# A change to a kernel

A Trainium2 kernel in Tile. Each change is traced through the code before it is run; then its result is given, and at the end why.

## The inputs

From the reference program:

~~~python
D_MODEL = 1024
BATCH = 1
SEQ = 256
DEPTH = 2
DEC_BATCH = 8
DEC_SEQ = 1
PAST_LEN = 256
PAGE_SIZE = 128
N_A_LAYERS = DEPTH // 2
N_B_LAYERS = DEPTH - N_A_LAYERS
S5_GROUP = 16
S5_GROUPS = D_MODEL // S5_GROUP
S5_STATE = 64
DT_MIN = 1e-3
DT_MAX = 1e-1
D_FF = 4 * D_MODEL
HEAD_DIM = 64
N_Q_HEADS = D_MODEL // HEAD_DIM
N_KV_HEADS = 4
Q_PER_KV = N_Q_HEADS // N_KV_HEADS
N_BRANCH = 3
CMP_BLOCK = 32
SEL_BLOCK = 64
N_SEL = 16
WINDOW = 512
CMP_HIDDEN = 4 * HEAD_DIM
Q_BLOCK = 64
ROPE_THETA = 10000.0
RMS_EPS = 1e-6
FORCE_SCORE = 1e3
kernel_name = 's5_nsa_yoco_decoder_step'
~~~

The reference program's inputs, by name, type and shape:

~~~text
x_prompt: float32 [1, 256, 1024]
x_sample: float32 [8, 1, 1024]
cache_cmp_kv: float32 [20, 128, 2, 4, 64]
cache_slc_kv: float32 [20, 128, 2, 4, 64]
cache_win_kv: float32 [8, 256, 2, 4, 64]
state_s5: float32 [1, 8, 64, 64, 2]
page_table: int32 [8, 2]
norm_mix: float32 [2, 1024]
norm_mlp: float32 [2, 1024]
w_up: float32 [2, 1024, 4096]
w_down: float32 [2, 4096, 1024]
s5_a_re: float32 [1, 64, 64]
s5_a_im: float32 [1, 64, 64]
s5_log_dt: float32 [1, 64]
s5_b_re: float32 [1, 64, 64, 16]
s5_b_im: float32 [1, 64, 64, 16]
s5_c_re: float32 [1, 64, 16, 64]
s5_c_im: float32 [1, 64, 16, 64]
s5_d: float32 [1, 1024]
s5_w_glu: float32 [1, 1024, 2048]
kv_norm: float32 [1024]
w_kv: float32 [1024, 1536]
k_norm: float32 [3, 64]
cmp_pos: float32 [2, 32, 64]
cmp_w1: float32 [2, 2048, 256]
cmp_w2: float32 [2, 256, 64]
nsa_w_in: float32 [1, 1024, 1072]
q_norm: float32 [1, 64]
nsa_w_o: float32 [1, 1024, 1024]
~~~

## The kernel

This version passes the check below. Parts that the changes do not touch are left out, as marked.

~~~python
import math
from contextlib import ExitStack
import numpy as np
import concourse.bass as bass
import concourse.tile as tile
from concourse import mybir
from concourse.masks import make_identity
NEG = -1e30
def _rope_tab(pos):
    f = np.power(np.float32(10000.0), -np.arange(32, dtype=np.float32) / np.float32(32)).astype(np.float32)
    a = np.asarray(pos, np.float32)[:, None] * f[None]
    c, s = np.cos(a), np.sin(a)
    return np.concatenate([c, c], 1), np.concatenate([-s, s], 1)
def shape_constants():
# ... lines 15 to 57 left out
    return np.ascontiguousarray(np.concatenate(list(d.values()), 1).astype(np.float32)), off
# ... lines 59 to 73 left out
NT = 264
# ... lines 75 to 79 left out
def exp_acc(nc, pool, out, x, shape):
    V = nc.vector
    t, k, r, q = (pool.tile(shape, F32, tag=f"ex{i}", name=f"ex{i}") for i in range(4))
    s2 = pool.tile(shape, I32, tag="ex4", name="ex4")
# ... lines 84 to 86 left out
    V.tensor_scalar(s2, t.bitcast(I32), 23, None, ALU.logical_shift_left)
# ... lines 88 to 92 left out
    V.scalar_tensor_tensor(out, q, 1.0, s2.bitcast(F32), ALU.add, ALU.mult)
def rsqrt_steps(nc, pool, out, v, shape, bufs=None):
    V = nc.vector
# ... lines 96 to 118 left out
F = dict(a=2, c=8, g=1, d=5, e=4)
def s5_stage(K, filler):
    nc, A, O = K.nc, K.A, K.O
    ident, ps = K.ident, K.ps
    V, S, G = nc.vector, nc.scalar, nc.gpsimd
# ... lines 124 to 126 left out
        return K.e8.tile(shape, dt, tag="e8", name=name)
# ... lines 128 to 233 left out
    pm = ps("tr")
# ... lines 235 to 237 left out
            for b in range(2):
                nc.tensor.matmul(pm[:, 0:73], sameT, sq[:, h, q, b], start=(h + q + b == 0), stop=(h + q + b == 9))
    E, ET, e3 = [None, None], [None, None], [None, None]
    for h in range(2):
        TT(Bl[:, h], Bl[:, h], gB[:, h].unsqueeze(1).to_broadcast([128, 2, 16, 16]), ALU.mult)
    def big(shape):
        n = int(np.prod(shape[1:]))
        return tp.tile([128, 2048], F32, tag="big", name="big")[:, 0:n]
    def powers_in(h):
        E[h] = e8([128, 2, 16, 4, 16], f"E{h}")
        e3[h] = p.tile([128, 2, 16, 16], F32, tag="e3", name="e3")
        cb = lambda x: x.unsqueeze(3).to_broadcast([128, 2, 16, 16])
        TT(e3[h], Bl[:, h], cb(ZR[:, h]), ALU.mult)
        w = big([128, 2, 16, 16]).rearrange("p (r s c) -> p r s c", r=2, c=16)
        TT(w, Bl[:, h, ::-1], cb(ZQ[:, h]), ALU.mult)
        TT(e3[h], e3[h], w, ALU.add)
        S.activation(E[h][:, :, :, 3], e3[h], AF.Copy)
        kb = lambda x: x[:, 1:4, h].unsqueeze(4).to_broadcast([128, 3, 2, 16, 16])
        o = E[h][:, :, :, 2::-1].rearrange("p r s t c -> p t r s c")
        TT(o, e3[h].unsqueeze(1).to_broadcast([128, 3, 2, 16, 16]), kb(PR), ALU.mult)
        w = big([128, 3, 2, 16, 16]).rearrange("p (k r s c) -> p k r s c", k=3, r=2, c=16)
        TT(w, e3[h][:, ::-1].unsqueeze(1).to_broadcast([128, 3, 2, 16, 16]), kb(CQ), ALU.mult)
        TT(o, o, w, ALU.add)
    def bbar_block(h):
        for b in range(2):
            hs = slice(64 * b, 64 * b + 64)
            S.activation(Bb[hs, :, :, 16 * b:16 * b + 16], e3[h][hs], AF.Copy)
    def transpose_in(h):
        ET[h] = e8([128, 8, 2, 128], f"ET{h}")
        ETf = ET[h].rearrange("p q r x -> p (q r) x")
        for i in range(0, 16, 4):
            pt = ps("tr")
            for j in range(4):
                q, ri = (i + j) // 2, (i + j) % 2
                nc.tensor.transpose(pt[:, 128 * j:128 * j + 128],
                                    E[h][:, ri, 2 * q:2 * q + 2].rearrange("p a t c -> p (a t c)"), ident)
            S.activation(ETf[:, i:i + 4], pt[:, 0:512].rearrange("p (n x) -> p n x", x=128), AF.Copy)
    St = [None, None]
    bu = p.tile([128, 2, 2, 16, 8], F32, tag="m2b", name="bu")
    def chunk_in(h):
        St[h] = e8([128, 2, 16, 73], f"St{h}")
        for ri in range(2):
# ... lines 280 to 286 stand in the diff
                    o = 146 * q + 73 * ri
                    for b in range(2):
                        for a in range(2):
                            nc.tensor.matmul(pt[a][64 * b:64 * b + 64, o:o + 73],
                                             ET[h][64 * a:64 * a + 64, qq, ri, 64 * b:64 * b + 64],
                                             U[64 * a:64 * a + 64, h, qq, b], start=True, stop=True)
            for a in range(2):
                pv_ = pt[a][:, 0:146 * n].rearrange("p (q r n) -> p r q n", r=2, n=73)
                sl = slice(2 * q0 + a, 2 * (q0 + n), 2)
                S.activation(St[h][:, :, sl, 8:73], pv_[:, :, :, 8:73], AF.Copy)
                S.activation(bu[:, h, :, sl], pv_[:, :, :, 0:8], AF.Copy)
    Fc = [None, None]
    def powers_out(h):
        Fc[h] = e8([128, 4, 2, 16, 16], f"Fc{h}")
        sh = [128, 4, 2, 16, 16]
        kb = lambda x: x[:, 1:5, h].unsqueeze(4).to_broadcast(sh)
        TT(Fc[h], Cl[:, h].unsqueeze(1).to_broadcast(sh), kb(PR), ALU.mult)
        w = big(sh).rearrange("p (k r s c) -> p k r s c", k=4, r=2, c=16)
        TT(w, Cl[:, h, ::-1].unsqueeze(1).to_broadcast(sh), kb(PQ), ALU.mult)
        TT(Fc[h], Fc[h], w, ALU.add)
    def expand(h):
        for b in range(2):
            hs = slice(64 * b, 64 * b + 64)
            S.activation(Fb[hs, :, :, :, 16 * b:16 * b + 16].rearrange("p k r s c -> p (k r s) c"),
                         Fc[h][hs].rearrange("p k r s c -> p (k r s) c"), AF.Copy)
    Kb = [None, None]
    dgn = sm.tile([128, 8], F32, name="dgn")
    dsk = sm.tile([128, 8, 16], F32, name="dsk")
    def kernels(h):
        Kb[h] = e8([128, 4, 4, 128], f"Kb{h}")
        zero(Kb[h].rearrange("p f d x -> p (f d x)"), 2048)
        pt = ps("mm")
        for f4 in range(4):
            o = 64 * f4
            for qd in range(4):
                sl = 4 * f4 + qd
                rows = slice(32 * qd, 32 * qd + 32)
                for ri in range(2):
                    nc.tensor.matmul(pt[rows, o + 16:o + 64], Bb[:, ri, sl], Fc[h][:, 0:3, ri, sl],
                                     start=(ri == 0), stop=(ri == 1))
                for ri in range(2):
                    nc.tensor.matmul(pt[rows, o:o + 16], Bb[:, ri, sl], Cl[:, h, ri, sl], start=(ri == 0), stop=False)
# ... lines 329 to 376 left out
    def conv(ft, py):
        for d in range(4):
            nc.tensor.matmul(py[:, 8 + 64 * d if d else 0:NT], Kb[ft // 4][:, ft % 4, d],
                             xh[:, ft, 8 if d else 0:NT - 64 * d], start=(d == 0), stop=False)
    def from_states(ft, py, eng):
        for t in range(4):
            for ri in range(2):
                for qd in range(4):
                    sl = 4 * (ft % 4) + qd
                    c0 = 8 if t else 0
                    nc.tensor.matmul(py[32 * qd:32 * qd + 32, c0 + 64 * t:72 + 64 * t], Fb[:, t, ri, sl],
                                     St[ft // 4][:, ri, sl, c0:72], start=False, stop=(t == 3 and ri == 1))
        ge = tp.tile([128, NT], F32, tag="ge", name="ge", bufs=2)
        S.activation(ge, py[:, 0:NT], AF.Gelu_apprx_tanh)
        S.activation(yh[0][:, ft], ge, AF.Copy)
        eng.tensor_tensor(yl[0][:, ft], ge, yh[0][:, ft].bitcast(F32), ALU.subtract)
# ... lines 393 to 408 left out
    chunk_in(1)
    pr = ps("tr")
    for t in range(4):
        lhs = etau[:, t:t + 1].to_broadcast([128, 128])
        for o, c, n in ((0, 16, 56), (56, 9, 7), (63, 72, 1)):
            nc.tensor.matmul(pr[:, 8 + 64 * t + o:8 + 64 * t + o + n], lhs, rB[:, c:c + n], start=True, stop=True)
        if t == 3:
            nc.tensor.matmul(pr[:, 0:8], lhs, rB[:, 0:8], start=True, stop=True)
    rb = sm.tile([128, NT], F32, name="rb")
    S.activation(rb, pr[:, 0:NT], AF.Copy)
    powers_out(0)
    TT(dgn, K.vec[:, 0:8], K.vec[:, 40:48], ALU.mult)
    TT(dsk, selq.unsqueeze(1).to_broadcast([128, 8, 16]), dgn.unsqueeze(2).to_broadcast([128, 8, 16]), ALU.mult)
    expand(0)
    scan_tables()
    kernels(0)
    bbar_block(1)
    xh = e8([128, 8, NT], "xhat")
    def xhat(h):
        f = slice(4 * h, 4 * h + 4)
        TT(xh[:, f], xp[:, f], rb.unsqueeze(1).to_broadcast([128, 4, NT]), ALU.mult)
    up(0)
    xhat(0)
    carry(0)
    filler(F["c"])
    yh[0], yl[0] = e8([128, 8, NT], "gh", F32R), e8([128, 8, NT], "gl", F32R)
    down(0, 0, 16)
    powers_out(1)
    filler(F["g"])
    pys = {}
    for ft in range(3):
        pys[ft] = ps("mm")
        conv(ft, pys[ft])
    for ft in range(4):
        if ft == 3:
            pys[ft] = ps("mm")
            conv(ft, pys[ft])
        from_states(ft, pys[ft], G)
    xhat(1)
    expand(1)
    kernels(1)
    up(1)
# ... lines 451 to 457 stand in the diff
        down(1, 8 * i, 8)
        for ft in (4 + 2 * i, 5 + 2 * i):
            from_states(ft, pys[ft], V)
    sn = p.tile([128, 2, 2, 16, 8], F32, tag="e3", name="sn")
    fin = sm.tile([128, 2, 2, 16], F32, name="fin")
    fw = sm.tile([128, 2, 16], F32, name="fw")
    for h in range(2):
        b_ = tp.tile([128, 2, 16, 8], F32, tag="sb", name="sb", bufs=1)
        m = lambda t: t[:, 1, h].unsqueeze(3).to_broadcast([128, 2, 16, 8])
        G.tensor_tensor(sn[:, h], st[:, h], m(PR), ALU.mult)
        G.tensor_tensor(b_, st[:, h, ::-1], m(PQ), ALU.mult)
        G.tensor_tensor(sn[:, h], sn[:, h], b_, ALU.add)
        G.tensor_tensor(sn[:, h, 0], sn[:, h, 0], bu[:, h, 0], ALU.add)
        G.tensor_tensor(sn[:, h, 1], sn[:, h, 1], bu[:, h, 1], ALU.subtract)
        c = St[h][:, :, :, 71]
        G.tensor_tensor(fin[:, h], c, SR[:, 1, h], ALU.mult)
        G.tensor_tensor(fw, c[:, ::-1], SQ[:, 1, h], ALU.mult)
        G.tensor_tensor(fin[:, h], fin[:, h], fw, ALU.add)
        G.tensor_tensor(fin[:, h], fin[:, h], St[h][:, :, :, 72], ALU.add)
        G.tensor_scalar(fin[:, h, 1], fin[:, h, 1], -1.0, None, ALU.mult)
    nc.sync.dma_start(O["s5_sample"], sn)
    nc.sync.dma_start(O["s5_prompt"], fin)
    filler(1000)
    return yh[0], yl[0]
def wload(K, src):
    raw = K.wr.tile([128, 8, 128], F32, tag="raw", name="raw")
    K.nc.sync.dma_start(raw, src)
    return raw
def wsplit(K, raw, n=8, parts=None):
    nc = K.nc
    for c in range(0, n, 4):
        h = K.wh.tile([128, 4, 128], F32R, tag="wh", name="wh")
        l = K.wh.tile([128, 4, 128], F32R, tag="wl", name="wl")
        for cols, src in parts or [(slice(0, 128), raw)]:
            nc.scalar.activation(h[:, :, cols], src[:, c:c + 4], AF.Copy)
            nc.vector.tensor_tensor(l[:, :, cols], src[:, c:c + 4], h[:, :, cols].bitcast(F32), ALU.subtract)
        for k in range(4):
            yield c + k, h[:, k], l[:, k]
def mm3(nc, out, wh, wl, xh, xl, start, stop):
    nc.tensor.matmul(out, wh, xh, start=start, stop=False)
    nc.tensor.matmul(out, wh, xl, start=False, stop=False)
    nc.tensor.matmul(out, wl, xh, start=False, stop=stop)
def split_x(K, src, h, l, g=None):
# ... lines 501 to 507 left out
class Norm:
    def __init__(self, K):
        self.K = K
# ... lines 511 to 513 left out
        nc, K = self.K.nc, self.K
# ... lines 515 to 521 left out
    def meansq(self):
        nc, K = self.K.nc, self.K
        pt = K.ps("tr")
# ... lines 525 to 528 left out
def glu(K, gh, gl, xp, x, on_tile):
    nc = K.nc
    wv = K.A["s5_w_glu"]
    for m in range(8):
        pts = []
        for i in (1, 0):
            raw = wload(K, wv[i, m])
            pt = K.ps("mm")
            pts.append(pt)
# ... lines 538 to 543 left out
        nc.vector.tensor_tensor(z, pts[1][:, 0:NT], sg, ALU.mult)
# ... lines 545 to 549 left out
def mlp(K, layer, xh, xl, norm, x, on_tile, side):
# ... lines 551 to 554 left out
    for m in range(32):
        raw = wload(K, wu[m])
        pt = K.ps("mm")
# ... lines 558 to 568 left out
    for m in range(8):
        pt = K.ps("mm")
# ... lines 571 to 583 left out
PO = 'po'
NEG = -1e30
NPOOL = 20
def e8(K, shape, name, dt=F32):
    return K.e8.tile(shape, dt, tag="e8", name=name)
# ... lines 589 to 591 left out
    K.w2 = c.tile([128, 4, 64], F32, name="w2")
    nc.scalar.dma_start(K.w2, K.A["cmp_w2"].rearrange("(x p) e -> p x e", p=128))
    K.gk = c.tile([128, 4, 64], F32, name="gk")
    nc.scalar.dma_start(K.gk.rearrange("p a d -> p (a d)"), K.A["gains"].broadcast_to((128, 256)))
def comp_setup(K):
# ... lines 597 to 599 left out
    K.ccT = c.tile([128, 2, 64], F32, name="ccT")
    rope_tables(K, K.ccT[:, 0], K.ccT[:, 1], K.cst("ccC"), K.cst("ccS"), 0)
    K.bias = c.tile([128, 4], F32, name="cbias")
    K.vcs = c.tile([128, 2, 64], F32, name="vcs")
    K.kcT = c.tile([128, 2, 64], F32, name="kcT")
# ... lines 605 to 609 left out
    G.tensor_tensor(T2[:, 32:64], s[:, 32:64], g[:, 0:32], ALU.mult)
def comp_norm(K, pool, out, src, n):
    nc, V = K.nc, K.nc.vector
    sq = pool.tile([n, 64], F32, tag="cn", name="csq", bufs=3)
    ss = pool.tile([n, 1], F32, tag="cs1", name="css", bufs=2)
    nc.scalar.activation(sq, src, AF.Square, accum_out=ss)
    V.tensor_scalar(ss, ss, 1.0 / 64, EPS, ALU.mult, ALU.add)
    ri = pool.tile([n, 1], F32, tag="cs1", name="cri", bufs=2)
    rsqrt_bits(nc, pool, ri, ss, [n, 1])
    y = pool.tile([n, 64], F32, tag="cn", name="cy", bufs=3)
    t = pool.tile([n, 64], F32, tag="cn", name="ct", bufs=3)
    V.tensor_tensor(y, src, K.ccT[0:n, 0], ALU.mult)
    V.tensor_tensor(t.rearrange("p (a b) -> p a b", a=2), src.rearrange("p (a b) -> p a b", a=2)[:, ::-1],
                    K.ccT[0:n, 1].rearrange("p (a b) -> p a b", a=2), ALU.mult)
    V.tensor_tensor(y, y, t, ALU.add)
    V.tensor_scalar(out, y, ri[:, 0:1], None, ALU.mult)
def sample_compress(K):
    nc = K.nc
    S, V, G = nc.scalar, nc.vector, nc.gpsimd
    pt = K.cp.tile([1, 16], I32, name="ptab")
    nc.sync.dma_start(pt, K.A["page_table"])
    K.pages = [nc.sync.value_load(pt[0:1, i:i + 1], min_val=0, max_val=NPOOL - 1) for i in range(16)]
    w1v = K.A["cmp_w1"]
    def load(s, hf):
        blk = K.fil.tile([128, 17, 8, 16], F32, tag="blk", name="blk", bufs=2)
        f = lambda t: t.rearrange("p l x -> p (l x)")
        for pg in range(16):
            nc.sync.dma_start(f(blk[:, pg]), K.A["cache_cmp"][s, hf, bass.ds(K.pages[pg], 1)].rearrange("o p x -> (o p) x"))
        nc.sync.dma_start(f(blk[:, 16]), K.A["cmp_pos"][s, hf])
        return blk
    def load_w(s, lc):
        w = K.wr.tile([128, 4, 256], F32, tag="raw", name="w1")
        nc.sync.dma_start(w, w1v[s][:, 4 * lc:4 * lc + 4])
        return w
    order = [(s, hf) for s in range(2) for hf in range(2)]
    blk = {o: load(*o) for o in order[:2]}
    comp_loads(K)
    yield
    comp_setup(K)
    yield
    w = {}
    for s in range(2):
# ... lines 652 to 658 stand in the diff
                    ll = 4 * lc + l
                    nc.tensor.matmul(pts[hf][:, 0:272], w[s, lc][:, l, 128 * hf:128 * hf + 128], blk[s, lc // 2][:, :, ll % 8],
                                     start=(ll == 0), stop=(ll == 15))
                if l == 1:
                    yield
            if s == 0 and lc % 2:
                blk[1, lc // 2] = load(1, lc // 2)
            yield
        if s == 0:
            K.chid = e8(K, [128, 2, 2, 256], "chid")
        for hf in range(2):
            bi = K.bias[:, 2 * s + hf:2 * s + hf + 1]
            S.activation(bi, pts[hf][:, 256:257], AF.Copy)
            S.activation(K.chid[:, s, hf], pts[hf][:, 0:256], AF.Gelu_apprx_tanh, bias=bi)
def comp_tail(K):
    nc = K.nc
    for bh in range(2):
        pc = K.ps("fl")
        for s in range(2):
            for hf in range(2):
                nc.tensor.matmul(pc[:, 64 * s:64 * s + 64], K.chid[:, s, hf, 128 * bh:128 * bh + 128],
                                 K.w2[:, 2 * s + hf], start=(hf == 0), stop=(hf == 1))
        nc.vector.tensor_copy(K.vcs[:, bh], pc[:, 64:128])
        kc = K.ld.tile([128, 64], F32, tag="cn", name="kc", bufs=3)
        comp_norm(K, K.ld, kc, pc[:, 0:64], 128)
        pk = K.ps("fl")
        nc.tensor.transpose(pk[0:64, 0:128], kc, K.ident)
        for g in range(4):
            nc.scalar.activation(K.kcT[64 * (g % 2):64 * (g % 2) + 64, g // 2, 32 * bh:32 * bh + 32],
                         pk[0:64, 0:128].rearrange("d (x g) -> d g x", g=4)[:, g], AF.Copy)
        yield
def sample_keys(K):
    nc = K.nc
    S, V, G = nc.scalar, nc.vector, nc.gpsimd
    yield from comp_tail(K)
    K.KTs = [e8(K, [128, 2, 2, 522], f"KTs{i}") for i in range(4)]
    for b in range(8):
        kt = K.KTs[b // 2][:, b % 2]
        G.tensor_copy(kt[:, :, 0:8], K.kcT[:, :, 8 * b:8 * b + 8])
        for pg in range(2):
            nc.sync.dma_start(kt[:, :, 8 + 128 * pg:136 + 128 * pg], K.A["slc_kT"][bass.ds(K.pages[2 * b + pg], 1)]
                              .rearrange("o p g t -> (o p) g t"))
# ... lines 701 to 704 left out
    K.gvec = K.tb.tile([128, 4], F32, name="gvec")
    nc.scalar.dma_start(K.gvec, K.A["gain_cols"])
    nc.vector.tensor_scalar(K.gvec[:, 3:4], K.gvec[:, 3:4], 0.125, None, ALU.mult)
    K.triR = K.tb.tile([128, 128], F32R, name="triR")
    nc.vector.tensor_copy(K.triR, K.cst("tri"))
    K.identR = K.tb.tile([128, 128], F32R, name="identR")
    nc.vector.tensor_copy(K.identR, K.ident)
    K.T = {}
# ... lines 713 to 717 left out
        K.T[nm] = (t1, t2)
def kv_setup(K):
    at = K.at
    K.sK = at.tile([128, 12, 8], F32, name="sK")
    K.KTp = at.tile([128, 2, 2, 256], F32, name="KTp")
    K.Vp = at.tile([128, 2, 2, 256], F32, name="Vp")
    K.vnew = at.tile([8, 2, 256], F32, name="vnew")
    K.Qbd = at.tile([128, 8, 2, 32], F32, name="Qbd")
    K.nc.gpsimd.memset(K.Qbd, 0.0)
    K.kv, K.done = {}, {}
def token_scales(K, norm):
    nc, V = K.nc, K.nc.vector
    at, ak = K.at, K.ak
    vx = norm.meansq()
    pt = K.ps("tr")
# ... lines 733 to 739 left out
    K.rt = at.tile([128, 3], F32, name="rt")
    rsqrt_bits(nc, ak, K.rt, vt, [128, 3])
    K.et = at.tile([128, 2], F32, name="et")
    V.tensor_scalar(K.et, vt[:, 0:2], EPS, None, ALU.mult)
    K.es = at.tile([128, 8], F32, name="es")
    V.tensor_scalar(K.es, vx[:, 0:8], EPS, None, ALU.mult)
    pr = K.ps("tr")
# ... lines 747 to 750 left out
    K.rstd = at.tile([128, NT], F32, name="rstd")
    nc.scalar.activation(K.rstd, pr[:, 0:NT], AF.Copy)
def kv_dense(K, br, xh, xl, queue, side):
# ... lines 754 to 756 left out
    for j in range(4):
        raw = wload(K, wv[4 * br + j])
        pt = K.ps("mm")
# ... lines 760 to 762 left out
        K.done[br] = j + 1
        if br > 0 and j == 1:
            queue.append(kv_post(K, br))
# ... lines 766 to 770 left out
    pt = K.ps(tag)
# ... lines 772 to 777 left out
    pt = K.ps(tag)
# ... lines 779 to 783 left out
def kv_post(K, br):
    nc = K.nc
    S, V, G = nc.scalar, nc.vector, nc.gpsimd
# ... lines 787 to 792 left out
    pk = token_major(K, "tr", kv[:, 0:2])
# ... lines 794 to 796 left out
    feature_major(K, "tr", K.KTp[:, :, br - 1], tm[:, :, 0:256])
    while K.done[br] < 4:
        yield
    pv = token_major(K, "tr", kv[:, 2:4])
# ... lines 801 to 805 left out
    ps8 = K.ps("tr")
# ... lines 807 to 812 left out
    S, V, G = nc.scalar, nc.vector, nc.gpsimd
# ... lines 814 to 842 left out
    K.w1p = [e8(K, [128, 2, 4, 256], f"w1p{i}") for i in range(2)]
    for lc in range(4):
        K.nc.sync.dma_start(K.w1p[lc // 2][:, lc % 2], w1v[0][:, 4 * lc:4 * lc + 4])
def prompt_compress(K):
    nc = K.nc
    S, V, G = nc.scalar, nc.vector, nc.gpsimd
# ... lines 849 to 851 left out
    K.blkP = ak.tile([128, 2, 16, 32], F32, tag="QT", name="blkP", bufs=1)
# ... lines 853 to 856 left out
        pt = K.ps(PO)
# ... lines 858 to 876 left out
    pc = K.ps(PO)
    for s in range(2):
        for hf in range(2):
            nc.tensor.matmul(pc[0:32, 64 * s:64 * s + 64], hid[:, s, hf], K.w2[:, 2 * s + hf],
                             start=(hf == 0), stop=(hf == 1))
    vc = ak.tile([32, 64], F32, name="vcp")
    V.tensor_copy(vc, pc[0:32, 64:128])
    kc = ak.tile([32, 64], F32, tag="cn", name="kcp", bufs=3)
    comp_norm(K, ak, kc, pc[0:32, 0:64], 32)
    yield
    K.kcb = at.tile([128, 2, 16], F32, name="kcb")
# ... lines 888 to 897 left out
    K.vcm = at.tile([64, 2, 8, 64], F32, name="vcm")
# ... lines 899 to 902 left out
def gates(K, xh, xl):
    nc = K.nc
    S, V, G = nc.scalar, nc.vector, nc.gpsimd
# ... lines 906 to 908 left out
    pt = K.ps("mm")
# ... lines 910 to 915 left out
    K.gp = at.tile([128, 2, 16, 3], F32, name="gp")
    pg = K.ps("tr")
# ... lines 918 to 920 left out
    K.gs = at.tile([128, 2, 3], F32, name="gs")
    pg = K.ps("tr")
    for bh in range(2):
        lt = ak.tile([48, 4, 32], F32, tag="pct", name="glt", bufs=1)
        V.tensor_tensor(lt, g[:, 4 * bh:4 * bh + 4].unsqueeze(2).to_broadcast([48, 4, 32]),
                        K.cst("maskH")[0:48].unsqueeze(1).to_broadcast([48, 4, 32]), ALU.mult)
        nc.tensor.matmul(pg[:, 4 * bh:4 * bh + 3], lt.rearrange("p b h -> p (b h)"), K.cst("sel3")[0:48],
                         start=True, stop=True)
    S.activation(K.gs, pg[:, 0:8].rearrange("p (b x) -> p b x", b=2)[:, :, 0:3], AF.Copy)
def q_dense(K, xh, xl, gp, queue):
    nc = K.nc
    S, V, G = nc.scalar, nc.vector, nc.gpsimd
    wv = K.A["w_q"][gp]
    for rp in range(2):
        for r in range(2):
            raw = wload(K, wv[2 * rp + r])
            pt = K.ps("mm")
# ... lines 938 to 940 left out
            if r == 1:
                G.tensor_copy(K.sK[:, 4 + 4 * gp + 2 * rp:6 + 4 * gp + 2 * rp], K.qr[gp][:, 2 * rp:2 * rp + 2, 0:8])
                queue.append(q_post(K, gp, rp))
            yield
def q_post(K, gp, rp):
    tag = "mm" if gp else "tr"
# ... lines 947 to 952 left out
def prompt_attn(K, oh, ol, side):
    nc = K.nc
    S, V, G = nc.scalar, nc.vector, nc.gpsimd
    aa = K.aa
    pcts = {}
    def cmp_branch(gp):
        cS = aa.tile([128, 2, 8, 8], F32, tag="cS", name="cS", bufs=1)
        pcs = K.ps('po' if gp else PO)
        for qt in range(2):
            for r in range(4):
                o = 64 * qt + 16 * r
                nc.tensor.matmul(pcs[:, o:o + 16], K.QT[:, 4 * gp + r, 128 * qt:128 * qt + 128], K.kcb[:, gp],
                                 start=True, stop=True)
        V.tensor_tensor(cS, pcs[:, 0:128].rearrange("p (q h n) -> p q h n", q=2, h=8),
                        K.cst("cmask").rearrange("p (q n) -> p q n", q=2).unsqueeze(2).to_broadcast([128, 2, 8, 8]),
                        ALU.add)
        m = aa.tile([128, 2, 8], F32, tag="cm", name="cm", bufs=2)
        V.tensor_reduce(m, cS, AX.X, ALU.max)
        V.scalar_tensor_tensor(m, m, -1e29, m, ALU.is_gt, ALU.mult)
        V.tensor_tensor(cS, cS, m.unsqueeze(3).to_broadcast([128, 2, 8, 8]), ALU.subtract)
        S.activation(cS, cS, AF.Exp)
        dn = aa.tile([128, 2, 8], F32, tag="cd", name="cd", bufs=2)
        V.tensor_reduce(dn, cS, AX.X, ALU.add)
        V.tensor_scalar(dn, dn, 1e-30, None, ALU.max)
        V.reciprocal(dn, dn)
        gv = K.gp[:, :, 8 * gp:8 * gp + 8, 0].rearrange("p q (g r) -> p q r g", g=2)
        for qt in range(2):
            V.tensor_tensor(dn[:, qt].rearrange("p (r g) -> p r g", g=2), dn[:, qt].rearrange("p (r g) -> p r g", g=2),
                            gv[:, qt], ALU.mult)
        V.tensor_tensor(cS, cS, dn.unsqueeze(3).to_broadcast([128, 2, 8, 8]), ALU.mult)
        pt = K.ps('po' if gp else PO)
        for qt in range(2):
            nc.tensor.transpose(pt[0:64, 128 * qt:128 * qt + 128], cS[:, qt].rearrange("p h n -> p (h n)"), K.ident)
        pcts[gp] = aa.tile([64, 256], F32, tag="pct", name="pct", bufs=2)
        S.activation(pcts[gp], pt[0:64, 0:256], AF.Copy)
    def scores(gp, rp, u):
        pair = K.ps("s2")
        banks = [pair[:, 0:512], pair[:, 512:1024]]
# ... lines 991 to 1007 left out
    def softmax(gp, rp, u, banks):
# ... lines 1009 to 1011 left out
        for g2 in range(2):
# ... lines 1013 to 1017 left out
            V.tensor_reduce(nm, sv, AX.X, ALU.max, negate=True)
            for i in range(n):
                S.activation(P[:, i], sv[:, i], AF.Exp, bias=nm[:, i:i + 1], accum_out=den[:, i:i + 1])
            V.reciprocal(den, den)
            g = K.gp[:, 0, head:head + 2, 1:3] if u == 0 else K.gp[:, 1, head:head + 1, 1:3]
            dv = den.rearrange("p (h b) -> p h b", b=2)
            V.tensor_tensor(dv, dv, g, ALU.mult)
            if (u > 0, g2) in PDA:
                for i in range(n):
                    S.activation(P[:, i], P[:, i], AF.Copy, scale=den[:, i:i + 1])
            else:
                (G if (u > 0, g2) in PDP else V).tensor_tensor(P, P, den.unsqueeze(2).to_broadcast([128, n, L]), ALU.mult)
            out.append(P)
        return out
    def transposed(gp, rp, u, Ps, PTs):
        for g2 in range(2):
            pt = K.ps("tr")
            Pf = Ps[g2].rearrange("p n k -> p (n k)")
            for j in range(4):
                nc.tensor.transpose(pt[:, 128 * j:128 * j + 128], Pf[:, 128 * j:128 * j + 128], K.ident)
            if u == 0:
                for r2 in range(2):
                    S.activation(PTs[r2][:, g2, :, 0:128],
                                 pt[:, 256 * r2:256 * r2 + 256].rearrange("p (b k) -> p b k", b=2), AF.Copy)
            else:
                dst, src = PTs[u - 1][:, g2, :, 128:384], pt.rearrange("p (b k) -> p b k", b=2)
                if g2 in CPA:
                    S.activation(dst, src, AF.Copy)
                else:
                    V.tensor_copy(dst, src)
    def values(gp, r, PT):
        po = K.ps(PO)
        nc.tensor.matmul(po[:, 0:256], K.vcm[:, gp, 2 * r:2 * r + 2].rearrange("p a d -> p (a d)"), pcts[gp],
                         start=True, stop=False)
        for br in range(2):
            for kt in range(2):
                for g2 in range(2):
                    g = 2 * gp + g2
                    rhs = PT[:, g2, br, 0:256] if kt == 0 else PT[:, g2, br, 256:384]
                    nc.tensor.matmul(po[64 * g2:64 * g2 + 64, 128 * kt:256], K.Vp[:, kt, br, 64 * g:64 * g + 64], rhs,
                                     start=False, stop=(br == 1 and kt == 1))
        split_x(K, po[:, 0:256], oh[:, 4 * gp + r, 8:NT], ol[:, 4 * gp + r, 8:NT])
# ... lines 1060 to 1069 stand in the diff
            gp, rp, u = units[i - 2]
            if u == 0:
                PTs = [aa.tile([128, 2, 2, 384], F32, tag="PT", name="PT", bufs=3) for _ in range(2)]
            transposed(gp, rp, u, sm.pop(i - 2), PTs)
            if u > 0:
                values(gp, 2 * rp + u - 1, PTs[u - 1])
        side(i, cmp_branch)
def rsqrt_pool(nc, pool, out, v, shape):
    G = nc.gpsimd
    y = pool.tile(shape, F32, tag="rs0", name="rs0")
    a = pool.tile(shape, F32, tag="rs1", name="rs1")
    s = pool.tile(shape, I32, tag="rs2", name="rs2")
    nc.vector.tensor_scalar(s, v.bitcast(I32), 1, None, ALU.logical_shift_right)
    nc.vector.tensor_scalar(y.bitcast(I32), s, -1.0, float(0x5F3759DF), ALU.mult, ALU.add)
    for i in range(3):
        G.tensor_tensor(a, y, y, ALU.mult)
        G.tensor_tensor(a, a, v, ALU.mult)
        G.tensor_scalar(a, a, -0.5, 1.5, ALU.mult, ALU.add)
        G.tensor_tensor(out if i == 2 else y, a, y, ALU.mult)
def sample_qk(K):
    nc = K.nc
    S, V, G = nc.scalar, nc.vector, nc.gpsimd
    at, ak = K.at, K.aa
    f = lambda t: t.rearrange("p a b -> p (a b)")
    sq = ak.tile([128, 12, 8], F32, name="ssq")
    S.activation(f(sq), f(K.sK), AF.Square)
    pt = K.ps("mm")
    nc.tensor.matmul(pt[:, 0:96], K.cst("bone"), f(sq), start=True, stop=True)
    v = ak.tile([128, 4, 8, 4], F32, tag="pe", name="sv", bufs=1).rearrange("p a b c -> p (a b c)")[:, 0:96]
    V.tensor_tensor(v.rearrange("p (a b) -> p a b", b=8), pt[:, 0:96].rearrange("p (a b) -> p a b", b=8),
                    K.es.unsqueeze(1).to_broadcast([128, 12, 8]), ALU.add)
    ri = ak.tile([128, 96], F32, name="sri")
    if 1:
        rsqrt_pool(nc, ak, ri, v, [128, 96])
    else:
        rsqrt_bits(nc, ak, ri, v, [128, 96])
    V.tensor_tensor(f(sq), f(K.sK), ri, ALU.mult)
    for (a, b, gi) in ((0, 2, 1), (2, 4, 2), (4, 12, 3)):
        V.tensor_scalar(sq[:, a:b], sq[:, a:b], K.gvec[:, gi:gi + 1], None, ALU.mult)
    pt = K.ps("mm")
    nc.tensor.matmul(pt[:, 0:96], K.cst("rot"), f(sq), start=True, stop=True)
    sR = at.tile([128, 12, 8], F32, name="sR")
    cs = K.cst("cs256")
    V.tensor_scalar(f(sq), f(sq), cs[:, 0:1], None, ALU.mult)
    V.scalar_tensor_tensor(f(sR), pt[:, 0:96], cs[:, 1:2], f(sq), ALU.mult, ALU.add)
    for i in range(4):
        for br in range(2):
            G.tensor_copy(K.KTs[i][:, :, :, 264 + 257 * br].rearrange("p b g -> p g b"),
                          sR[:, 2 * br:2 * br + 2, 2 * i:2 * i + 2])
    nc.sync.dma_start(K.O["new_k"], sR[:, 0:4])
    nc.sync.dma_start(K.O["new_v"], K.vnew)
    for gp in range(2):
        for g2 in range(2):
            hs = slice(64 * g2, 64 * g2 + 64)
            c = 8 * gp + 4 * g2
            G.tensor_copy(K.Qbd[hs, :, gp, c:c + 4].rearrange("p b r -> p r b"), sR[hs, 4 + 4 * gp:8 + 4 * gp])
def load_values(K, bh):
    nc = K.nc
    t = [e8(K, [128, 4, 2, 256], f"vr{bh}{br}") for br in range(2)]
    for b4 in range(4):
        b = 4 * bh + b4
        for pg in range(2):
            nc.sync.dma_start(t[0][:, b4, pg], K.A["slc_v"][bass.ds(K.pages[2 * b + pg], 1)]
                              .rearrange("o t x -> (o t) x"))
        nc.sync.dma_start(t[1][:, b4], K.A["cache_win_kv"][b, :, 256:512].rearrange("(g t) x -> t g x", t=128))
    return t
def sample_attn(K, oh, ol):
    nc = K.nc
    S, V, G = nc.scalar, nc.vector, nc.gpsimd
    aa = K.aa
# ... lines 1140 to 1146 stand in the diff
                    b = 4 * bh + b4
                    nc.tensor.matmul(pp[32 * b4:32 * b4 + 32, 0:n], K.Qbd[:, b, gp],
                                     K.KTs[b // 2][:, b % 2, gp, o:o + n], start=(gp == 0), stop=(gp == 1))
        if bh == 0:
            vr[1] = load_values(K, 1)
        yield
        P = aa.tile([128, 522], F32, tag="sP", name="sP", bufs=1)
        m = aa.tile([128, 3], F32, tag="sm", name="sm", bufs=2)
        den = aa.tile([128, 3], F32, tag="sden", name="sden", bufs=2)
        segs = ((p1[:, 0:8], 0, 8), (p1[:, 8:265], 8, 265), (p2[:, 0:257], 265, 522))
        for i, (src, a, b) in enumerate(segs):
            V.tensor_reduce(m[:, i:i + 1], src, AX.X, ALU.max, negate=True)
        for i, (src, a, b) in enumerate(segs):
            S.activation(P[:, a:b], src, AF.Exp, bias=m[:, i:i + 1], accum_out=den[:, i:i + 1])
        V.reciprocal(den, den)
        V.tensor_tensor(den, den, K.gs[:, bh], ALU.mult)
        for i, (src, a, b) in enumerate(segs):
            V.tensor_scalar(P[:, a:b], P[:, a:b], den[:, i:i + 1], None, ALU.mult)
        yield
        pe = aa.tile([128, 4, 8, 4], F32, tag="pe", name="pe", bufs=1)
        for b in range(4):
            V.tensor_tensor(pe[:, b], K.cst("pexp").rearrange("p (b n g) -> p b n g", b=4, g=4)[:, b],
                            P[:, 0:8].unsqueeze(2).to_broadcast([128, 8, 4]), ALU.mult)
        pn = aa.tile([128, 2, 8], F32, tag="pn", name="pn", bufs=1)
        for br in range(2):
            c = 264 + 257 * br
            V.tensor_scalar(pn[:, br], K.cst("mask8")[:, 8 * bh:8 * bh + 8], P[:, c:c + 1], None, ALU.mult)
        pt = K.ps("mm")
        for j, c in enumerate((8, 136, 265, 393)):
            nc.tensor.transpose(pt[:, 128 * j:128 * j + 128], P[:, c:c + 128], K.ident)
        pts = [K.tmp.tile([128, NT], F32, tag="t", name="pts") for _ in range(2)]
        for br in range(2):
            S.activation(pts[br][:, 0:256], pt[:, 256 * br:256 * br + 256], AF.Copy)
        yield
        pt = K.ps("mm")
        nc.tensor.transpose(pt[:, 0:128], pe.rearrange("p b n g -> p (b n g)"), K.ident)
        for br in range(2):
            nc.tensor.transpose(pt[0:8, 128 + 128 * br:256 + 128 * br], pn[:, br], K.ident)
        ptx = aa.tile([128, 3, 128], F32, tag="ptx", name="ptx", bufs=1)
        S.activation(ptx[:, 0], pt[:, 0:128], AF.Copy)
        S.activation(ptx[0:8, 1:3], pt[0:8, 128:384].rearrange("p (a x) -> p a x", a=2), AF.Copy)
        yield
        po = K.ps("mm")
        for br in range(2):
            nc.tensor.matmul(po[:, 0:256], ptx[0:8, 1 + br], K.vnew[:, br], start=(br == 0), stop=False)
        for br in range(2):
            for pg in range(2):
# ... lines 1194 to 1207 stand in the diff
        src = pt[0:64, 0:128].rearrange("d (b h) -> d h b", b=4)
        for gp in range(2):
            for g2 in range(2):
                c = 8 * gp + 4 * g2
                S.activation(os[64 * g2:64 * g2 + 64, 4 * gp:4 * gp + 4, 4 * bh:4 * bh + 4], src[:, c:c + 4], AF.Copy)
        yield
    split_x(K, os, oh[:, :, 0:8], ol[:, :, 0:8])
def out_proj(K, oh, ol, x, split, on_tile):
    nc = K.nc
    wv = K.A["nsa_w_o"]
    def part(m, gps):
        n = 4 * len(gps)
        raw = K.wr.tile([128, n, 128], F32, tag="raw", name="raw")
        nc.sync.dma_start(raw, wv[m][:, 4 * gps[0]:4 * gps[0] + n])
        pt = K.ps("mm")
        for k, h, l in wsplit(K, raw, n):
            kk = 4 * gps[0] + k
            mm3(nc, pt[:, 0:NT], h, l, oh[:, kk], ol[:, kk], k == 0, k == n - 1)
        nc.vector.tensor_tensor(x[:, m], x[:, m], pt[:, 0:NT], ALU.add)
        if gps[-1] == 1:
            on_tile(m)
    for m in range(split):
        part(m, (0,))
    for m in range(8):
        part(m, (1,) if m < split else (0, 1))
def build(ctx, tc, A, O):
    nc = tc.nc
    K = Ctx()
    K.nc, K.tc, K.A, K.O = nc, tc, A, O
    _, off = shape_constants()
    cp = K.cp = ctx.enter_context(tc.tile_pool(name="cp", bufs=1))
    phase = ExitStack()
    pools = {}
    def psum(ctx, name, bufs):
# ... lines 1242 to 1248 stand in the diff
    psum(ctx, "pc", PSC)
    psum(phase, "pp", PSA)
    wid = max(v[1] for v in off.values())
    ctile = cp.tile([128, wid], F32, name="cst")
    K.cst = lambda n: ctile[:, off[n][0]:off[n][1]]
    K.ident, K.mask4 = cp.tile([128, 128], F32, name="ident"), K.cst("mask4")
    make_identity(nc, K.ident)
    K.ones = cp.tile([128, 128], F32, name="ones")
    nc.vector.memset(K.ones, 1.0)
    K.vec = cp.tile([128, 198], F32, name="vec")
    K.e8 = ctx.enter_context(tc.tile_pool(name="e8", bufs=E8N))
    K.wr = ctx.enter_context(tc.tile_pool(name="wr", bufs=4))
    K.load_cst = lambda: nc.scalar.dma_start(ctile, A["cst"])
    ft = lambda dt, name: e8(K, [128, 8, NT], name, dt)
    K.wh = ctx.enter_context(tc.tile_pool(name="wh", bufs=4))
    with ExitStack() as es:
        K.fil = es.enter_context(tc.tile_pool(name="fil", bufs=1))
        K.s5p = es.enter_context(tc.tile_pool(name="s5", bufs=1))
        K.s5s = es.enter_context(tc.tile_pool(name="s5s", bufs=1))
        K.s5t = es.enter_context(tc.tile_pool(name="s5t", bufs=1))
        es.enter_context(tc.manual_schedule())
        steps = sample_compress(K)
        def filler(n):
            for _ in range(n):
                next(steps, None)
        gh, gl = s5_stage(K, filler)
    K.act = ctx.enter_context(tc.tile_pool(name="act", bufs=1))
    K.tmp = ctx.enter_context(tc.tile_pool(name="tmp", bufs=6))
    K.tb = ctx.enter_context(tc.tile_pool(name="tb", bufs=1))
    x = ft(F32, "x")
    xh, xl = ft(F32R, "xh"), ft(F32R, "xl")
    n1 = Norm(K)
    def on1(m):
        split_x(K, x[:, m], xh[:, m], xl[:, m], K.vec[:, 16 + m:17 + m])
        n1.add(x[:, m])
    glu(K, gh, gl, K.xp, x, on1)
    with ExitStack() as es:
        K.hid = es.enter_context(tc.tile_pool(name="hid", bufs=1))
        kh, kl = ft(F32R, "kh"), ft(F32R, "kl")
        n2 = Norm(K)
        def on2(m):
            split_x(K, x[:, m], kh[:, m], kl[:, m], K.vec[:, 32 + m:33 + m])
            n2.add(x[:, m])
            if m == 1:
                compress_weights(K)
        K.ld = es.enter_context(tc.tile_pool(name="ld", bufs=2))
        keys = sample_keys(K)
        def side(m):
            next(keys, None)
            if m == 10:
                attn_tables(K)
            if m >= 16 and m % 2:
                b = (m - 16) // 2
                with tc.issue_after([i for i in nc.cur_bb.bb.instructions if i.engine == nc.sync.engine][-1]):
                    nc.sync.dma_start(O["win_old"][b], A["cache_win_kv"][b, 1:256])
# ... lines 1304 to 1310 stand in the diff
        K.QT = K.at.tile([128, 8, 256], F32, name="QT")
        with ExitStack() as ek:
            K.ak = ek.enter_context(tc.tile_pool(name="ak", bufs=1))
            kv_setup(K)
            queue, comp, qs = [], [], []
            def steps_of(plan):
                it = iter(plan)
                def step():
                    while queue and next(queue[0], "end") == "end":
                        queue.pop(0)
                    for c in next(it, ""):
                        next((comp if c == "c" else qs)[0], None)
                return step
            def split_q():
                K.qh, K.ql = ft(F32R, "qh"), ft(F32R, "ql")
                for m in range(8):
                    split_x(K, x[:, m], K.qh[:, m], K.ql[:, m], K.vec[:, 8 + m:9 + m])
                    yield
            qs.append(split_q())
            def step_0():
                if not K.kv.get("scales"):
                    K.kv["scales"] = True
                    token_scales(K, n2)
            kv_dense(K, 0, kh, kl, queue, step_0)
            kv_scale(K)
            queue.append(kv_post(K, 0))
            comp.append(prompt_compress(K))
            step = steps_of(PLAN)
            kv_dense(K, 1, kh, kl, queue, step)
            K.qr = {0: K.ak.tile([128, 4, NT], F32, tag="kv", name="qr0", bufs=3)}
            def do_kv2():
                kv_dense(K, 2, kh, kl, queue, step)
            def do_q0():
                for _ in q_dense(K, K.qh, K.ql, 0, queue):
                    step()
            for f in (do_kv2, do_q0) if KVQ else (do_q0, do_kv2):
                f()
            gates(K, K.qh, K.ql)
            step()
            K.qr[1] = ft(F32, "qr1")[:, 0:4]
            queue1 = []
            q1 = q_dense(K, K.qh, K.ql, 1, queue1)
            for i in range(Q1):
                next(q1)
                step()
            while queue:
                step()
            for _ in comp[0]:
                pass
        oh, ol = ft(F32R, "oh"), ft(F32R, "ol")
        with ExitStack() as ek:
            K.aa = ek.enter_context(tc.tile_pool(name="aa", bufs=1))
            def side_a(cmp_branch):
                yield from q1
                for q in queue1:
                    yield from q
                cmp_branch(1)
                yield
            def side_b():
                sample_qk(K)
                yield
                yield from sample_attn(K, oh, ol)
            steps = []
            def side(i, cmp_branch):
                if not steps:
                    steps.extend([side_a(cmp_branch), side_b()])
                for _ in range(SIDE[i]):
# ... lines 1378 to 1387 stand in the diff
            split_x(K, x[:, m], yh[:, m], yl[:, m], K.vec[:, 24 + m:25 + m])
            n3.add(x[:, m])
        out_proj(K, oh, ol, x, SPLIT, on3)
    with ExitStack() as es:
        K.hid = es.enter_context(tc.tile_pool(name="hid", bufs=1))
        def on4(m):
# ... lines 1394 to 1405 stand in the diff
_OUTS = (("y", (8, 128, 264)), ("cmp_kv", (128, 4, 264)), ("slc_kv_prompt", (256, 512)), ("win_kv_prompt", (256, 512)),
         ("win_old", (8, 255, 512)), ("new_k", (128, 4, 8)), ("new_v", (8, 2, 256)),
         ("s5_prompt", (128, 2, 2, 16)), ("s5_sample", (128, 2, 2, 16, 8)))
def tiles(w, k=8):
    K_, M = w.shape
    return w.reshape(K_ // (128 * k), k, 128, M // 128, 128).transpose(3, 0, 2, 1, 4)
def inputs_of(x):
    cat = np.concatenate
    cmp = x["cache_cmp_kv"].reshape(20, 4, 2, 8, 2, 2, 4, 64).transpose(5, 2, 0, 4, 7, 3, 1, 6).reshape(2, 2, 20, 128, 128)
    pos = x["cmp_pos"].reshape(2, 2, 8, 128).transpose(0, 1, 3, 2)
    slc, win = x["cache_slc_kv"], x["cache_win_kv"]
    w_in = x["nsa_w_in"][0]
    wq = w_in[:, 0:1024].reshape(8, 128, 2, 2, 4, 64).transpose(2, 4, 1, 0, 3, 5).reshape(2, 4, 128, 8, 128)
    wo = x["nsa_w_o"][0].reshape(2, 2, 4, 64, 8, 128).transpose(4, 1, 3, 0, 2, 5).reshape(8, 128, 8, 128)
    gains = cat([x["k_norm"].reshape(1, 192), x["q_norm"].reshape(1, 64)], 1)
    vecs = cat([x["norm_mix"].reshape(16, 128), x["norm_mlp"].reshape(16, 128), x["kv_norm"].reshape(8, 128),
                x["s5_d"].reshape(8, 128)])
    xs, xpr = x["x_sample"].reshape(8, 1024), x["x_prompt"].reshape(256, 1024)
    uc = xpr.reshape(8, 8, 4, 2, 8, 2, 2, 16).transpose(5, 2, 7, 3, 4, 6, 1, 0).reshape(2, 4, 16, 2, 8, 2, 64)
    us = xs.reshape(8, 2, 8, 2, 2, 16).transpose(3, 5, 1, 2, 4, 0)[:, None]
    us = cat([np.zeros((2, 3, 16, 2, 8, 2, 8), us.dtype), us], 1)
    chunks = cat([us, np.zeros((2, 4, 16, 2, 8, 2, 1), us.dtype), uc[..., 56:63], uc[..., 0:56], uc[..., 63:64]], -1)
    chunks = chunks.reshape(128, 2, 8, 2, 73)
    cols = xpr.reshape(8, 8, 4, 8, 128).transpose(4, 3, 2, 1, 0).reshape(128, 8, 256)
    cols = cat([xs.reshape(8, 8, 128).transpose(2, 1, 0), cols], 2)
    al = [x[n].reshape(32, 2, 64).transpose(1, 2, 0).reshape(128, 32) for n in ("s5_a_re", "s5_a_im")]
    al = np.stack(al + [np.repeat(x["s5_log_dt"].reshape(32, 2).T, 64, 0)], 1)
    return dict(
        x_chunks=chunks, x_cols=cols, s5_al=al, vecs=cat([vecs.T, small_constants()], 1),
        s5_b=np.stack([x[n].reshape(2, 16, 2, 64, 16).transpose(2, 3, 0, 1, 4).reshape(128, 2, 16, 16)
                       for n in ("s5_b_re", "s5_b_im")], 2),
        s5_c=np.stack([x[n].reshape(2, 16, 2, 16, 64).transpose(2, 4, 0, 1, 3).reshape(128, 2, 16, 16)
                       for n in ("s5_c_re", "s5_c_im")], 2),
        s5_gain=np.repeat(x["norm_mix"][0].reshape(2, 16, 2, 16).transpose(2, 0, 1, 3), 64, 0),
        state_s5=x["state_s5"].reshape(8, 2, 16, 2, 64, 2).transpose(3, 4, 1, 5, 2, 0).reshape(128, 2, 2, 16, 8),
        gains=gains, gain_cols=cat([gains.reshape(4, 64), gains.reshape(4, 64)], 1).T,
        page_table=x["page_table"].reshape(1, 16), cache_cmp=cmp,
        slc_kT=slc[:, :, 0].reshape(20, 128, 2, 2, 64).transpose(0, 3, 4, 2, 1).reshape(20, 128, 2, 128),
        slc_v=slc[:, :, 1].reshape(20, 128, 256),
        win_kT=win[:, :, 0].reshape(8, 256, 2, 2, 64).transpose(0, 3, 4, 2, 1).reshape(8, 128, 2, 256),
        cache_win_kv=win.reshape(8, 256, 512),
        s5_w_glu=tiles(x["s5_w_glu"][0])[:, 0].reshape(2, 8, 128, 8, 128),
# ... lines 1448 to 1482 left out
~~~

## The check

Each version is built for the chip and then run in the instruction-level simulator with its race detector on. The run must end, and the outputs must be finite and agree with the reference within bounds. A version can fail by a data race, a semaphore race, a deadlock, NaN or inf, wrong values, a read of memory that it has not written, or a refusal by the build. The simulator fills memory that was never written with NaN and refuses most reads of bytes that still belong to an earlier tile. Tile gives a tile its slot at its first write; tiles of one tag take their slots in the order in which the code first writes them, while other ready work may be reordered; a deadlock over slots is found when the kernel is built.

## Change 1, to the kernel above

~~~diff
--- before.py
+++ after.py
@@ -280,7 +280,7 @@
             S.activation(St[h][:, ri, :, 0:8], st[:, h, ri], AF.Copy, scale=1.0 - 2 * ri)
         for q0 in range(0, 8, 3):
             n = min(3, 8 - q0)
-            pt = [ps("mm"), ps("tr")]
+            pt = [ps("mm"), ps("mm")]
             for q in range(n):
                 qq = q0 + q
                 for ri in range(2):
@@ -451,7 +451,7 @@
     filler(F["d"])
     carry(1)
     for ft in range(4, 8):
-        pys[ft] = ps("mm" if ft < 7 else "tr")
+        pys[ft] = ps("mm")
         conv(ft, pys[ft])
     filler(F["e"])
     for i in range(2):
@@ -652,7 +652,7 @@
         for lc in range(4):
             w[s, lc] = load_w(s, lc)
         yield
-        pts = [K.ps("fl"), K.ps("fl")]
+        pts = [K.ps("fl"), K.ps("fb")]
         for lc in range(4):
             for l in range(4):
                 for hf in range(2):
@@ -1060,10 +1060,11 @@
     units = [(gp, rp, u) for gp in range(2) for rp in range(2) for u in range(3)]
     sc, sm = {}, {}
     n = len(units)
-    cmp_branch(0)
     for i in range(n + 2):
         if i < n:
             sc[i] = scores(*units[i])
+        if i == 0:
+            cmp_branch(0)
         if 1 <= i <= n:
             sm[i - 1] = softmax(*units[i - 1], sc.pop(i - 1))
         if i >= 2:
@@ -1140,7 +1141,8 @@
     os = aa.tile([128, 8, 8], F32, name="os")
     vr = {0: load_values(K, 0)}
     for bh in range(2):
-        p1, p2 = K.ps("mm"), K.ps("mm")
+        pair = K.ps("s2")
+        p1, p2 = pair[:, 0:512], pair[:, 512:1024]
         for pp, o, n in ((p1, 0, 265), (p2, 265, 257)):
             for gp in range(2):
                 for b4 in range(4):
@@ -1194,14 +1196,14 @@
                 for b4 in range(4):
                     nc.tensor.matmul(po[32 * b4:32 * b4 + 32, 0:256], pts[br][:, 128 * pg + 32 * b4:128 * pg + 32 * b4 + 32],
                                      vr[bh][br][:, b4, pg], start=False, stop=(br == 1 and pg == 1))
-        pc = K.ps("mm")
-        nc.tensor.matmul(pc[:, 0:64], ptx[:, 0], K.vcs[:, bh], start=True, stop=True)
+        pc = po[:, 256:320]
+        nc.tensor.matmul(pc, ptx[:, 0], K.vcs[:, bh], start=True, stop=True)
         t = K.tmp.tile([128, NT], F32, tag="t", name="so")[:, 0:256].rearrange("p (g d) -> p g d", g=4)
         V.tensor_tensor(t, po[:, 0:256].rearrange("p (g d) -> p g d", g=4),
                         K.cst("maskg").unsqueeze(2).to_broadcast([128, 4, 64]), ALU.mult)
         o = aa.tile([128, 64], F32, tag="so2", name="so2", bufs=1)
         V.tensor_reduce(o, t.rearrange("p g d -> p d g"), AX.X, ALU.add)
-        V.tensor_tensor(o, o, pc[:, 0:64], ALU.add)
+        V.tensor_tensor(o, o, pc, ALU.add)
         yield
         pt = K.ps("mm")
         nc.tensor.transpose(pt[0:64, 0:128], o, K.ident)
@@ -1242,7 +1244,13 @@
         pool = ctx.enter_context(tc.tile_pool(name=name, bufs=1, space=PSUM))
         for tag in bufs:
             pools[tag] = pool, bufs[tag], tag
+    K.mm = ["mm"]
     def ps(tag):
+        if tag == "mm":
+            tag = K.mm[0]
+            K.mm.append(K.mm.pop(0))
+            if tag == "s2":
+                return ps(tag)[:, 0:512]
         pool, bufs, t = pools[tag]
         return pool.tile([128, 1024 if tag == "s2" else 512], F32, tag=t, name="ps_" + tag, bufs=bufs)
     K.ps = ps
@@ -1304,7 +1312,8 @@
         mlp(K, 0, xh, xl, n1, x, on2, side)
     phase.close()
     psum(ctx, "pa", PSB)
-    pools["mm"] = pools["fl"]
+    wide = ["fl", "s2", "s2"]
+    K.mm = list(wide)
     with ExitStack() as es:
         K.at = es.enter_context(tc.tile_pool(name="at", bufs=1))
         K.aq = es.enter_context(tc.tile_pool(name="aq", bufs=1))
@@ -1378,10 +1387,12 @@
                     next(steps[0], None)
                 for _ in range(SIDB[i]):
                     next(steps[1], None)
+            K.mm = ["fl"]
             prompt_attn(K, oh, ol, side)
             for s in steps:
                 for _ in s:
                     pass
+            K.mm = list(wide)
         yh, yl = ft(F32R, "yh"), ft(F32R, "yl")
         n3 = Norm(K)
         def on3(m):
@@ -1394,12 +1405,12 @@
             nc.sync.dma_start(O["y"][m], x[:, m])
         mlp(K, 1, yh, yl, n3, x, on4, lambda m: None)
 E8N = 9
-PSC = dict(fl=2, tr=3)
-PSA = dict(mm=3)
-PSB = dict(s2=1,po=1)
-SIDE = (3,1,1,1,0,0,1,1,1,1,0,0,0,0)
+PSC = dict(fl=1, tr=2)
+PSA = dict(mm=4, fb=1)
+PSB = dict(s2=2, po=1)
+SIDE = (1,1,1,1,1,1,1,1,1,1,0,0,0,0)
 SIDB = (1,2,2,2,2,2,2,2,0,0,0,0,0,0)
-Q1 = 2
+Q1 = 1
 KVQ = 0
 PLAN = ('cccc', 'qqq', 'qqq', 'qq', '', 'c', 'c', 'c', 'c', 'c', '', 'c', 'c', 'c', 'c', 'c')
 SPLIT = 3
~~~

### Trace

1. The hunks in order.
   - `chunk_in`: second PSUM tile moves from tag `tr` to `mm`.
   - `pys[7]`: from `tr` to `mm`.
   - `sample_compress`: second accumulator moves to new tag `fb`.
   - `prompt_attn`: `cmp_branch(0)` moves after `scores` of unit 0.
   - `sample_attn`: `p1, p2` become halves of one `s2` pair.
   - `sample_attn`: `pc` becomes columns 256:320 of `po`.
   - `ps`: `mm` resolves through the rotating list `K.mm`.
   - After `phase.close()`: `K.mm` becomes `["fl", "s2", "s2"]`.
   - Around `prompt_attn`: `K.mm` is `["fl"]`, then wide again.
   - Constants: `PSC`, `PSA`, `PSB`, `SIDE`, and `Q1` from 2 to 1. `SIDB` is unchanged.

2. PSUM space. The Trainium skill's PSUM page gives 8 banks of 2 KiB per partition. First phase: fl 1 + tr 2 + mm 4 + fb 1 = 8. Second phase: fl 1 + tr 2 + two `s2` tiles of two banks each (4) + po 1 = 8. Both fit exactly.

3. The S5 phase. Do four `mm` slots suffice? `chunk_in` needs two per trip, both evacuated in that trip. `pys[0..2]` take three slots and `pys[3]` the fourth. `kernels(1)` takes a slot after `from_states` has read one. Then `pys[4..7]` hold all four until their `from_states`. Work between them is `filler(F["e"])` and `down(1, ...)`. The printed filler takes `K.ps("fl"), K.ps("fb")`, not `mm`. The body of `down` is left out, but in the old code three `mm` slots were all held by `pys[4..6]` there, so a use of `mm` in it would already have been stuck. This count closes.

4. One `fl` slot in `comp_tail`. `pc` is read by `tensor_copy` and `comp_norm`, and only then does `pk` get its transpose, which needs `kc`, made from `pc`. No reader of `pc` depends on `pk`. In `sample_compress`, the `pts` for s = 1 wait on the two activations of s = 0. No cycle.

5. The `tr` count of two. `token_scales` gets `vx` from `meansq`, which takes one `tr` tile inside, then takes `pt` and later `pr`. The last printed use of `vx` is `V.tensor_scalar(K.es, vx[:, 0:8], ...)`, ahead of `pr`. Lines 747 to 750 are left out, so nothing more is claimed here.

6. The `ps` rotation. `tag = K.mm[0]` followed by `K.mm.append(K.mm.pop(0))` yields fl, s2, s2, fl, and so on. `return ps(tag)[:, 0:512]` returns one whole bank of a pair, and consumers slice below 512. `ps("s2")` itself skips the rotation. Legal.

7. `pc = po[:, 256:320]`. Is clearing by `start=True` harmful? The PSUM page says `first_mm` clears written-bits over the whole bank and quadrants but leaves data alone. In code order, every `po` accumulation stands before the `pc` matmul, and no matmul adds to `po` after it. Tile gives two TensorE instructions in one bank queue order, and a VectorE read against a TensorE write is serialized by bank. `V.tensor_tensor(o, o, pc, ALU.add)` has one PSUM input. It closes on the queue order.

8. `s2` pairs. At trip i, `scores(i)` takes a pair while `softmax(i-1)` drains the previous one. The sample pair enters in `side(i)` and waits for a release that `softmax(i-1)` gives. `softmax(i)` does not depend on `scores(i+1)`, so the next pair can be released too. No cycle appears. Moving `cmp_branch(0)` only puts `pcts[0]` later, still before the first `values`, at i = 3.

9. Now `Q1` and `SIDE` together. `q_dense` for gp = 1 makes four yields: (rp, r) = (0,0), (0,1), (1,0), (1,1). On r = 1 it does `G.tensor_copy(K.sK[:, 4 + 4 * gp + 2 * rp:6 + 4 * gp + 2 * rp], ...)`. For gp = 1 that writes `sK[:, 8:10]` at (0,1) and `sK[:, 10:12]` at (1,1).

10. The old schedule. `Q1` = 2 runs (0,0) and (0,1). `SIDE[0]` = 3 then runs (1,0), (1,1) and the start of the first `q_post`. Only after that does `SIDB[0]` = 1 call `next(steps[1], None)`, which runs `sample_qk(K)` up to its yield. All twelve columns of `K.sK` were written by then.

11. The new schedule. `Q1` = 1 runs (0,0), with no `sK` write. In `side(0)`, `SIDE[0]` = 1 runs (0,1), writing `sK[:, 8:10]`. `SIDB[0]` is still 1, so the second loop immediately enters `side_b` and executes `sample_qk(K)`. (1,0) comes in `side(1)`, and (1,1), the writer of `sK[:, 10:12]`, in `side(2)`.

12. Does `sample_qk` read those columns? `S.activation(f(sq), f(K.sK), AF.Square)` flattens all of `sK`, [128, 12, 8], that is 96 columns. Columns 80 to 95 are `sK[:, 10:12]`. Later `V.tensor_tensor(f(sq), f(K.sK), ri, ALU.mult)` reads them again.

13. Could another line fill them first? `kv_setup` allocates `K.sK` and does no memset on it; its memset is of `K.Qbd`. The columns that `q_dense` writes start at 4, and gp = 0 covers 4:8. The reads of `sR` need only columns 0:4 from the k side and 4:12 from the q side, so the naming leaves 10:12 to (1,1) alone. `while queue: step()` does not advance `q1`: `steps_of` calls only `comp` and `qs`, and `qs` holds `split_q`.

14. Could Tile move the write ahead of the read? Dependencies follow code order. With the read traced first, the later `tensor_copy` becomes a write after a read and is held behind it. So no schedule supplies the data.

15. The rest of the timing. Scores for gp = 1 begin at i = 6. Six side steps have run by then: three for `q1`, three into `queue1`. Whether the first `q_post` is finished depends on its yields, in lines 947 to 952, which are left out. `cmp_branch(1)` must run by `side(8)`, with nine steps available; it turns on the same lines. Not needed for the verdict.

16. How step 12 shows itself. `K.sK` lies in the SBUF pool `at`, opened after the S5, `hid` and `ld` pools closed. Its last 64 bytes per partition were never written under this tile. They either still belong to an earlier tile, which the simulator refuses to read, or are untouched NaN fill. Both are a read of data that was not put there, met at the first Square in `side(0)`, before any output could turn NaN.

17. Weighing. The PSUM changes close as far as printed, with `pc` sharing the bank of `po` the subtlest. The read of `sK[:, 10:12]` two trips before its write is certain on every schedule and comes first. The forecast is a read of unwritten memory or of another tile's bytes, with NaN as the less likely label for the same event.

Verdict before the run: it reads memory that it has not written, or goes out of bounds (chance of passing: 4 in 100).

### Result

The version read memory that it had not written, or went out of bounds.

~~~text
RuntimeError: Attempt to read data for sbuf tensor sK_4949 (id: 735) accessed memory that's potentially conflicting with
  - hh1_2294 (line 553, 
~~~

## Trying a fix

Steps 11, 12 and 16 hold: the message, cut after "line 553, ", shows `sK_4949` (id 735) read over bytes of earlier tile `hh1_2294`. `SIDB[0]` set against `Q1 = 1` is the fault; `sample_qk` must start in `side(2)`, after `SIDE[2]` runs (1,1).

~~~diff
--- before.py
+++ after.py
@@ -1410,5 +1410,5 @@
 PSB = dict(s2=2, po=1)
 SIDE = (1,1,1,1,1,1,1,1,1,1,0,0,0,0)
-SIDB = (1,2,2,2,2,2,2,2,0,0,0,0,0,0)
+SIDB = (0,0,5,2,2,2,2,2,0,0,0,0,0,0)
 Q1 = 1
 KVQ = 0
~~~

All twelve `sK` columns are written before `sample_qk`. The five early sample steps fall in `side(2)`, so later trips keep their order, and the four value tiles still precede `oh` and `ol` in tag `e8`. The `s2` pair waits only for `softmax(1)`. PSUM totals stay eight banks. The main risk is `cmp_branch(1)`, which must run by `side(8)`: two yields per `q_post` are likely and fit, three would fail. Another hidden slot fault is possible. Chance of passing: 77 in 100.

The patched version passed the check.

The pass confirms that the patch cures the fault with `SIDE` and `Q1` unchanged; it was not run on a chip. It also bears out `cmp_branch(1)` in time, where the try guessed at the yields of `q_post`. "must start in `side(2)`" is too strong as far as `sK` goes: that is the earliest trip. The sample steps in `side(0)` and `side(1)` are given up.

## Why change 1 failed

Dependencies follow traced order, so a read must be traced after the writes of the parts that it covers; a later write is otherwise held behind the read. The old kernel was protected by `Q1 = 2` with `SIDE[0]` = 3, which finished (1,1) before `SIDB[0]` ran. A chip would be harmed too, since the code has the queries of four heads (two columns of two heads each) computed from stale bytes, wrong and silent (not run).

The trace in hindsight. The forecast was right, by the real cause. Steps 9 to 12 decided it.

Step 4 is false in one number: "the two activations of s = 0". The loop over `hf` issues two activations each, so four read `pts`, two per slot; the conclusion stands. Step 13 is false in "`steps_of` calls only `comp` and `qs`": its step also advances `queue[0]`, but `queue` holds `kv_post` and `q_post` generators and never `q1`, so that conclusion stands too.

Step 16 left open stale bytes or NaN fill; the message settles it as stale. The pass of the patched version settles the doubts on PSUM slots in steps 3 to 8 and on `cmp_branch(1)` in step 15 only for the check, the latter under the `SIDE` of the change itself. Steps 3, 5 and 15 rested partly on left-out lines and said so. No second fault showed.

To carry over. When a change moves generator steps between a prologue count such as `Q1` and interleaving tables such as `SIDE` and `SIDB`, count which yield writes each part of a shared tile, and check that this write is traced before the first read that needs that part.
